# A change to a kernel

A Trainium2 kernel in raw Bass. Each change is traced through the code before it is run; then its result is given, and at the end why.

## The inputs

From the reference program:

~~~python
D_MODEL = 1024
BATCH = 1
SEQ = 512
DEPTH = 1
DEC_BATCH = 8
DEC_SEQ = 4
PAST_LEN = 1024
PAGE_SIZE = 128
HEAD_DIM = 64
FOX_HEADS = 8
DSW_HEADS = 8
FOX_W = FOX_HEADS * HEAD_DIM
DSW_W = DSW_HEADS * HEAD_DIM
DSW_WINDOWS = (128, 512, 2048)
DSW_DILATIONS = (1, 4, 16)
DSW_TAPS = DSW_WINDOWS[0] // DSW_DILATIONS[0] + 1
DSW_MAX_WINDOW = max(DSW_WINDOWS)
FFN_HIDDEN = ((8 * D_MODEL + 3 * 256 - 1) // (3 * 256)) * 256
Q_BLOCK = 128
ROPE_THETA = 10000.0
RMS_EPS = 1e-6
SCALE = HEAD_DIM ** -0.5
FORGET_BIAS_BASE = 2.0
IN_SIZES = (FOX_W, FOX_W, FOX_W, FOX_HEADS, DSW_W, DSW_W, DSW_W, D_MODEL, D_MODEL)
IN_COLS = sum(IN_SIZES)
kernel_name = "fox_dilated_window_hybrid_step"
_drawn_inputs = setup_inputs
def setup_inputs(seed: int = 0) -> dict:
    key = jax.random.key(seed)
    ks = iter(jax.random.split(key, 32))
    f32 = jnp.float32
    def nrm(shape, scale=1.0):
        return scale * jax.random.normal(next(ks), shape, f32)
    n_pages = PAST_LEN // PAGE_SIZE
    n_phys = (5 * DEC_BATCH * n_pages + 3) // 4
    win = min(DSW_MAX_WINDOW, PAST_LEN)
    inp = {}
    inp["x_prompt"] = nrm((BATCH, SEQ, D_MODEL))
    inp["x_sample"] = nrm((DEC_BATCH, DEC_SEQ, D_MODEL))
    inp["cache_k_fox"] = nrm((DEPTH, n_phys, PAGE_SIZE, FOX_HEADS, HEAD_DIM))
    inp["cache_v_fox"] = nrm((DEPTH, n_phys, PAGE_SIZE, FOX_HEADS, HEAD_DIM))
    inp["cache_logf_fox"] = jax.nn.log_sigmoid(
        FORGET_BIAS_BASE + 2.0 * jax.random.uniform(next(ks), (DEPTH, n_phys, PAGE_SIZE, FOX_HEADS), f32)
        + nrm((DEPTH, n_phys, PAGE_SIZE, FOX_HEADS), 0.5))
    inp["state_k_dsw"] = nrm((DEPTH, DEC_BATCH, win, DSW_HEADS, HEAD_DIM))
    inp["state_v_dsw"] = nrm((DEPTH, DEC_BATCH, win, DSW_HEADS, HEAD_DIM))
    inp["page_table"] = jax.random.permutation(next(ks), n_phys)[:DEC_BATCH * n_pages].reshape(
        DEC_BATCH, n_pages).astype(jnp.int32)
    inp["norm1_g"] = 1.0 + nrm((DEPTH, D_MODEL), 0.02)
    inp["w_in"] = nrm((DEPTH, D_MODEL, IN_COLS), D_MODEL ** -0.5)
    inp["b_f"] = FORGET_BIAS_BASE + 2.0 * jax.random.uniform(next(ks), (DEPTH, FOX_HEADS), f32)
    inp["q_norm_fox"] = 1.0 + nrm((DEPTH, HEAD_DIM), 0.02)
    inp["k_norm_fox"] = 1.0 + nrm((DEPTH, HEAD_DIM), 0.02)
    inp["q_norm_dsw"] = 1.0 + nrm((DEPTH, HEAD_DIM), 0.02)
    inp["k_norm_dsw"] = 1.0 + nrm((DEPTH, HEAD_DIM), 0.02)
    inp["w_o_fox"] = nrm((DEPTH, FOX_W, D_MODEL), FOX_W ** -0.5)
    inp["w_o_dsw"] = nrm((DEPTH, DSW_W, D_MODEL), DSW_W ** -0.5)
    inp["w_out"] = nrm((DEPTH, D_MODEL, D_MODEL), D_MODEL ** -0.5)
    inp["norm2_g"] = 1.0 + nrm((DEPTH, D_MODEL), 0.02)
    inp["w_gate"] = nrm((DEPTH, D_MODEL, FFN_HIDDEN), D_MODEL ** -0.5)
    inp["w_up"] = nrm((DEPTH, D_MODEL, FFN_HIDDEN), D_MODEL ** -0.5)
    inp["w_down"] = nrm((DEPTH, FFN_HIDDEN, D_MODEL), FFN_HIDDEN ** -0.5)
    return inp
def setup_inputs(seed=0):
    import zlib
    import numpy as np
    out = dict(_drawn_inputs(seed))
    spreads = {}
    factors = {'cache_logf_fox': 3.939,
     'norm1_g': 2.825,
     'q_norm_fox': 8.0,
     'k_norm_fox': 2.821,
     'q_norm_dsw': 8.0,
     'k_norm_dsw': 3.01,
     'norm2_g': 3.91}
    for name, (base, spread) in spreads.items():
        noise = np.random.default_rng([zlib.crc32(name.encode()), seed]).standard_normal(out[name].shape)
        drawn = base * np.exp(spread * noise) if base else spread * noise
        out[name] = __import__('jax').numpy.asarray(drawn.astype(out[name].dtype))
    for name, factor in factors.items():
        out[name] = (out[name] * factor).astype(out[name].dtype)
    return out
~~~

## The kernel

This version passes the check below. Parts that the changes do not touch are left out, as marked.

~~~python
import concourse.bass as bass
from concourse import mybir
from contextlib import ExitStack
D, TP, DB, DS = 1024, 512, 8, 4
TS = DB * DS
T = TP + TS
HALF = T // 2
KT = D // 128
HD, H = 64, 8
W = H * HD
NPAIR = W // 128
FFN, KF = 2816, 22
# ... lines 13 to 16 left out
PT_ = [128, 128, 128, 128, TS]
FOX, DSW = 0, 1
NCH = [NPG + 1, 6]
NALL = NCH[0] + NCH[1]
NKF = 3
KD = KF // 2
PASSES = ((0, 0), (0, 1), (1, 0))
COL_F, COL_G = 3 * W, 3 * W + H + 3 * W
BLOCKS = [W, 0, 3 * W + H + W, 3 * W + H, 2 * W, 3 * W + H + 2 * W]
C_ID, C_MEAN, C_ONE, C_TRI, C_NTRI, C_LC, C_COS, C_SIN, C_DM, C_FM = 0, 128, 256, 384, 512, 1408, 1920, 2240, 2560, 2584
C_END = 2588
def program(nc, x_prompt, x_sample, cache_k, cache_v, cache_lf, state_k, state_v, page_table, norm1_g, w_in, b_f,
# ... lines 29 to 34 left out
    with ctx:
        ctx.enter_context(nc.allow_non_contiguous_dma(reason="small parameter vectors"))
        names = set()
        def sem(name):
            return ctx.enter_context(nc.semaphore(name))
# ... lines 40 to 48 left out
        def put(shape, at=None, part=128):
            n = 1
            for s in shape:
                n *= s
            if at is None:
                at = cur[0]
                cur[0] += n + -n % 8
            assert at + n <= ARENA, (at, n)
            count[0] += 1
            return shaped(nc.alloc_sbuf_tensor_at(f"buffer{count[0]}", [part, n], f32, offset=arena_at + 4 * at)[:, :], shape)
        def put_r(name, shape, at):
            n = 1
            for s in shape:
                n *= s
            assert at + n <= ARENA, (at, n)
            t = nc.alloc_sbuf_tensor_at(name, [128, n], mybir.dt.float32r, offset=arena_at + 4 * at)
            return shaped(t[:, :], shape)
        cp = put([C_END + 4])
        ident = cp[:, C_ID:C_ID + 128]
        mean1 = cp[:, C_MEAN:C_MEAN + 128]
        ones = cp[:, C_ONE:C_ONE + 128]
        tri = cp[:, C_TRI:C_TRI + 128]
        ntri = cp[:, C_NTRI:C_NTRI + 896]
        logc = cp[:, C_LC:C_LC + 512]
        cosr = cp[:, C_COS:C_COS + 320].rearrange("p (t d) -> p t d", d=64)
        sinr = cp[:, C_SIN:C_SIN + 320].rearrange("p (t d) -> p t d", d=64)
        dmask = cp[:, C_DM:C_DM + 24].rearrange("p (c q) -> p c q", q=4)
        fmask = cp[:, C_FM:C_FM + 4]
        SEL = cur[0]
        sel = put([H, 128], part=8)
        onr = put([W], SEL)
        WDr = put([2, KD, 128], C_TRI)
        epsc = put([1])
        gains = put([4, HD])
        g1 = put([KT])
        g2 = put([KT])
# ... lines 85 to 90 stand in the diff
        lfa = put([5, H])
        negcT = put([TP], part=8)
        Qs = put([2, DB, NPAIR, 2, DS])
        mx = put([4, 1])
        mx2 = put([4, 1])
        negm = put([4, 1])
        rs = put([4, 1])
# ... lines 98 to 105 stand in the diff
        rows = put([4, 5, W], Z + 12288)
# ... lines 107 to 123 stand in the diff
        Vf = put([NCH[0], W], Z + 16896)
        Vd = put([NCH[1], W], Z + 21504)
        Kr = put([5, W], Z + 24576)
        Kx = put([4, W], Z + 2048)
        lfp = put([NCH[0], H], Z + 27136)
        cneg = put([NCH[0], H], Z + 27208)
        mp = put([128], Z + 27280)
        mcol = put([1], Z + 27408)
# ... lines 132 to 139 stand in the diff
        std2 = put([T], Z + 32256)
        tmpM = put([2, T], Z + 32800)
        Hhl = put_r("h_split", [2, KF, T], Z + 8192)
        sg = put([2, T], Z + 32128)
        tmpH = put([T], Z + 33216)
        WSD = put_r("wd_split", [2, 2, KD * 128], Z)
        yT = put([2, T], X2at)
        yst = put([2, 5, 128], X2at + 1088)
        bank = [ctx.enter_context(nc.psum_tensor(f"bank{i}", [128, 512], f32)) for i in range(8)]
# ... lines 149 to 154 left out
        xp_v = x_prompt[0].rearrange("(t p) n -> p t n", p=128)
        xs_v = x_sample.rearrange("b s n -> (b s) n")
        win_v = w_in[0].rearrange("(k p) n -> p k n", p=128)
# ... lines 158 to 163 left out
        lfs_v = lf_s[0]
        wof_v = [w[0].rearrange("(k p) n -> p k n", p=128) for w in (w_o_fox, w_o_dsw)]
        wx_v = w_out[0].rearrange("(k p) n -> p k n", p=128)
        wg_v = [w[0].rearrange("(k p) n -> p k n", p=128) for w in (w_gate, w_up)]
        wd_v = w_down[0].rearrange("(k p) n -> p k n", p=128)
# ... lines 169 to 183 stand in the diff
        st_k = sem("rows_stored")
        st_lf = sem("logf_stored")
        sts = sem("sample_rows_stored")
        cT_ps, cT_sb, cb_ps, cb_sb, nd_ok = sem("cT_in_psum"), sem("cT_ready"), sem("c_in_psum"), sem("negc_ready"), sem("ndiag_ready")
        Qs_ok = sem("Qs_ready")
        s_ps, s_mx, s_nm, p_ok, pt_ps, pt_a, pt_v, o_ps, r_ok, a_ok, at_ps, at_ok = [sem("pa_" + s) for s in (
            "scores", "max_step", "negmax", "probs", "probsT_psum", "probsT_act", "probsT_dve", "out_psum", "recip",
            "out_rows", "outT_psum", "outT_ready")]
        vf_in, l_in, vd_in = [sem(s) for s in ("vfox_in", "lfox_in", "vdsw_in")]
        k_in = [sem(f"keys_in{s}") for s in range(NKF + NCH[1])]
        w_in_ = [sem(f"w_in{s}") for s in range(4)]
        wh_ok, wl_ok, prod_ps, g_ok = sem("w_hi"), sem("w_lo"), sem("product_halves"), sem("gate_copied")
        cc_ps, cc_ok = sem("sc_in_psum"), sem("sc_ready")
        kt_ps, kt_a, kt_v, ktq = sem("skT_psum"), sem("skT_act"), sem("skT_dve"), sem("skT_used")
        sc_ps, s1_ok, mp_ok, mt_ps, m_col, dg_ok, mb_ps, sub_ok, sp_ok, sum_ok, so_ps, ri_ok, on_ok, ot_ps, sat_ok = [sem("sa_" + n) for n in (
            "scores", "biased", "chunk_max", "max_T", "max", "max_diag", "max_bc", "shifted", "probs", "sums", "outputs", "recip", "rows", "rows_T", "outT")]
        cpy = sem("state_copied")
        sg_ok, tg_ok, mt_ok, mh_ok, m_ok = sem("gates_sigmoid"), sem("merge_step"), sem("m_whole"), sem("m_hi"), sem("m_ready")
        h_ok = sem("h_ready")
        sil_ok, gm_ok, ht_ok, hh_ok, hid_ok = sem("ffn_sigmoid"), sem("ffn_gate_mul"), sem("hidden_whole"), sem("hidden_hi"), sem("hidden_ready")
        wd_in = [sem(f"wd_in{s}") for s in range(2)]
# ... lines 205 to 225 stand in the diff
            for n in range(12):
                blk, kh = n // 2, n % 2
# ... lines 228 to 235 stand in the diff
            ring = lambda s: WR[:, s].rearrange("p (k n) -> p k n", n=128)
            def pages(b, first):
                page = [sp.value_load(ptab[0:1, ds(b * NPG + n, 1)], min_val=0, max_val=n_phys - 1) for n in range(NPG)]
                if not first:
                    sp.wait_ge(cc_ps, b)
# ... lines 241 to 245 left out
                sp.dma_start(ring(0), win_v[:, :, ds(COL_G + b * 256, 128)]).then_inc(w_in_[0], 32)
                def keys(ch, src, rows=128):
                    sp.dma_start(key_rows(ch)[0:rows], src).then_inc(k_in[key_slot(ch)], 16)
                for ch in range(NCH[0]):
                    if not (first and ch < NKF):
                        sp.wait_ge(kt_ps, b * NALL + (ch - NKF + 1 if ch >= NKF else ch - 8))
# ... lines 252 to 255 left out
                for n in range(4):
                    if not first:
                        sp.wait_ge(kt_ps, b * NALL - NCH[1] + n + 1)
                    keys(NCH[0] + n, sk_v[ds(b, 1), 512 + 128 * n:640 + 128 * n].rearrange("a g n -> (a g) n"))
                if not first:
                    sp.wait_ge(kt_ps, b * NALL)
# ... lines 262 to 265 left out
                sp.dma_start(ring(1), win_v[:, :, ds(COL_G + b * 256 + 128, 128)]).then_inc(w_in_[1], 32)
# ... lines 267 to 280 left out
            for m in range(8):
                if m < 2:
                    sp.wait_ge(wl_ok, 16 + m - 1)
                elif m < 4:
                    sp.wait_ge(kt_ps, DB * NALL)
# ... lines 286 to 296 left out
            sp.wait_ge(sat_ok, 4 * DB)
            for b in range(5, DB):
                shift(b)
            for n in range(16):
                m, kh = n // 2, n % 2
                if n >= 2:
                    sp.wait_ge(dl_ok, n - 1)
                sp.dma_start(WDr[:, kh], wd_v[:, KD * kh:KD * kh + KD, m * 128:(m + 1) * 128]).then_inc(wd_in[kh], 16)
            sp.wait_ge(cpy, 16 * 2 * DB)
            sp.wait_ge(st_k, 16 * 4)
            sp.wait_ge(st_lf, 16)
            sp.wait_ge(sts, 16 * 5)
        @block.gpsimd
        def _(pool):
            nc.gpsimd.memset(epsc, EPS).then_inc(eps_ok, 1)
# ... lines 312 to 317 stand in the diff
            for blk, out_p, out_s in ((0, kfp_v, kfs_v), (2, kdp_v, kds_v)):
                pool.wait_ge(row_ok, 5 * blk + 5)
                pool.dma_start(out_p, rows[:, blk, 0:4, :]).then_inc(st_k, 16)
                if blk == 0:
                    pool.dma_start(out_s.rearrange("b s n -> (b s) n"), rows[0:TS, blk, 4, :]).then_inc(sts, 16)
                else:
                    pool.dma_start(out_s[:, PAST - DS:PAST, :], rows[0:TS, blk, 4, :]).then_inc(sts, 16)
            for k, out_p, out_s in ((0, vfp_v, vfs_v), (1, vdp_v, vds_v)):
                pool.wait_ge(z_used, 5 * (4 + k) + 5)
                pool.dma_start(out_p, vrows[:, 0:4, k * W:(k + 1) * W]).then_inc(st_k, 16)
                if k == 0:
                    pool.dma_start(out_s.rearrange("b s n -> (b s) n"), vrows[0:TS, 4, k * W:(k + 1) * W]).then_inc(sts, 16)
                else:
                    pool.dma_start(out_s[:, PAST - DS:PAST, :], vrows[0:TS, 4, k * W:(k + 1) * W]).then_inc(sts, 16)
# ... lines 332 to 334 left out
            for k in range(2):
                for j in range(2):
                    nc.gpsimd.tensor_copy(Qs[64 * j:64 * j + 64, k, :, :, j, :],
                                          qkT[64 * j:64 * j + 64, 8 + 4 * k:12 + 4 * k, TP:T].rearrange("p c (b q) -> p b c q", q=DS)).then_inc(Qs_ok, 1)
            pool.wait_ge(Qs_ok, 4)
            for h in range(H):
                pool.wait_ge(cb_sb, h + 1)
                nc.gpsimd.tensor_tensor(ndiag[:, h], negc[:, h].rearrange("p (c n) -> p c n", n=128),
                                        tri.rearrange("p (a n) -> p a n", a=1).to_broadcast([128, 4, 128]), ALU.add).then_inc(nd_ok, 1)
            pool.wait_ge(at_ok, 32)
            nc.gpsimd.memset(mp, 0.0).then_inc(z_init, 1)
            nc.gpsimd.memset(onr, 0.0).then_inc(z_init, 1)
            for t in (Vf, lfp):
# ... lines 348 to 361 stand in the diff
                    nc.scalar.activation(dst[:, hf * HALF:(hf + 1) * HALF], bank[6 + hf][:, 0:HALF], ACT.Sqrt, bias=epsc).then_inc(ok, 1)
            def hi(dst, src, whole, n, done):
                act.wait_ge(whole, n)
                nc.scalar.copy(dst, src).then_inc(done, 1)
            def wq_hi(n):
                act.wait_ge(wq_in[n % 2], 16 * (n // 2) + 16)
# ... lines 368 to 392 stand in the diff
                    nc.scalar.activation(sq[0:P, t % 2, 0:W], rows[0:P, blk, t, :], ACT.Square).then_inc(zs_ok, 1)
                wq_hi(2 * blk + 3)
                act.wait_ge(zs_sum, 5 * blk + 5)
                nc.scalar.activation(ssum[:, blk], ssum[:, blk], ACT.Sqrt, bias=epsc, scale=1.0 / HD).then_inc(zs_std, 1)
# ... lines 397 to 409 stand in the diff
            nc.scalar.copy(negcT[0:8], bank[6][0:8, :]).then_inc(cT_sb, 1)
            for u in range(0, 16, 2):
                blk, c = u // 4, u % 4
                dst = qkT[:, 8 * (blk % 2) + 4 * (blk // 2) + c]
                sc = 1.0 if blk % 2 == 0 else HD ** -0.5
                act.wait_ge(tr_ps, u + 1)
                b0 = 2 * (u % 3)
                nc.scalar.activation(dst[:, 0:TP], bank[b0][:, :], ACT.Copy, scale=sc)
                nc.scalar.activation(dst[:, TP:T], bank[b0 + 1][:, 0:TS], ACT.Copy, scale=sc).then_inc(tr_a, 1)
            act.wait_ge(st_k, 16 * 4)
            act.wait_ge(sts, 16 * 5)
            for h in range(H):
                act.wait_ge(cb_ps, h + 1)
                nc.scalar.copy(negc[:, h], bank[6 + h % 2][:, :]).then_inc(cb_sb, 1)
            def outT(p, i):
                n = 4 * p + i
                act.wait_ge(at_ps, n + 1)
                nc.scalar.copy(AT[:, p // 4, p % 4, i * 128:(i + 1) * 128],
                               bank[6 + i % 2][:, 0:128]).then_inc(at_ok, 1)
            def step(p, u, first=False, last=False):
                if not last:
# ... lines 431 to 433 left out
                    nc.scalar.activation(PP[:, u % 2, 0:N], PP[:, u % 2, 0:N], ACT.Exp, bias=negm[:, u % 4],
                                         accum_out=rs[:, u % 4]).then_inc(p_ok, 1)
                if (u - 1) % 2 == 0 and not (first and u < 1):
                    N = 128 * ((u - 1) // 2 + 1)
                    act.wait_ge(pt_ps, 8 * p + u)
                    nc.scalar.copy(PTs[:, 0, 0:N], bank[2][:, 0:N]).then_inc(pt_a, 1)
# ... lines 440 to 447 left out
            def w_hi(c, s, first=False, gates=False):
# ... lines 449 to 454 left out
                nc.scalar.copy(WS[:, s % 2, 0], WR[:, s]).then_inc(wh_ok, 1)
            def gate(b, s, hf):
                act.wait_ge(prod_ps, 4 * b + 2 * s + hf + 1)
                act.wait_ge(c_in, 16)
                nc.scalar.copy(zg[:, ds(2 * b + s, 1), hf * HALF:(hf + 1) * HALF].rearrange("p a n -> p (a n)"),
                               bank[6 + hf][:, 0:HALF]).then_inc(g_ok, 1)
            act.wait_ge(z_init, 9)
            def keysT(b, ch):
                act.wait_ge(kt_ps, b * NALL + ch + 1)
                nc.scalar.copy(KTs[:, ch % 3], bank[TB[ch % 3]][:, :]).then_inc(kt_a, 1)
            def batch(b, first=False, last=False):
# ... lines 466 to 474 left out
                nc.scalar.activation(S1, S1, ACT.Exp).then_inc(sp_ok, 1)
# ... lines 476 to 483 left out
            for ch in range(0, NALL, 2):
                keysT(0, ch)
            batch(0, first=True)
            with act.Fori(1, DB - 1) as b:
                batch(b)
            batch(DB - 1, last=True)
            w_hi(17, 1)
# ... lines 491 to 498 stand in the diff
                hi(X2[:, 0, m], tmpM[:, m % 2], mt_ok, m + 1, mh_ok)
            for c in range(26, 34):
                w_hi(c, c % 4)
            for m in range(8):
                act.wait_ge(h_ok, m + 1)
                if m >= 2:
                    act.wait_ge(sq2_used, m - 1)
                nc.scalar.activation(sq2[:, m % 2], xT[:, m], ACT.Square).then_inc(sq2_ok, 1)
            stds(sq2_used, std2_ok, std2)
            for k in range(KT):
                hi(X2[:, 0, k], tmpM[:, k % 2], ut_ok, k + 1, uh_ok)
            def d_hi(n):
# ... lines 511 to 516 left out
                nc.scalar.copy(WSD[:, s, 0], WDr[:, s].rearrange("p k n -> p (k n)")).then_inc(dh_ok, 1)
            def silu(m, s, last=False):
# ... lines 519 to 525 left out
                act.wait_ge(c_in, 16)
                nc.scalar.copy(Hhl[:, 0, ds(m, 1)].rearrange("p a n -> p (a n)"), tmpH).then_inc(hh_ok, 1)
# ... lines 528 to 536 left out
            def yrows(m, s, warm):
# ... lines 538 to 540 left out
                nc.scalar.copy(yst[:, s, 0:4, :], bank[4 + 2 * s][:, :].rearrange("p (t n) -> p t n", n=128))
                nc.scalar.copy(yst[0:TS, s, 4, :], bank[5 + 2 * s][0:TS, 0:128]).then_inc(yst_ok, 1)
                act.wait_ge(yst_ok, m + 1)
                act.dma_start(yp_v[:, :, ds(m * 128, 128)], yst[:, s, 0:4, :]).then_inc(y_st[s], 16)
                act.dma_start(ys_v[:, ds(m * 128, 128)], yst[0:TS, s, 4, :]).then_inc(y_st[s], 16)
# ... lines 546 to 549 left out
                if m >= 1:
                    yrows(m - 1, (m - 1) % 2, m >= 3)
            yrows(7, 1, True)
            for s in range(2):
                act.wait_ge(y_st[s], 32 * 4)
# ... lines 555 to 564 stand in the diff
            def scaled(std, rok, ok, g, src, sdt, tmp, whole_ok, hi_ok):
                dve.wait_ge(std, 2)
                V.reciprocal(sdt, sdt).then_inc(rok, 1)
                dve.wait_ge(rok, 1)
                for k in range(KT + 1):
                    if k < KT:
                        if k >= 2:
                            dve.wait_ge(ok, k - 1)
# ... lines 573 to 597 stand in the diff
                    P = PT_[t]
                    dve.wait_ge(zs_ok, 5 * blk + t + 1)
                    V.reduce_sum(ssum[0:P, blk, t, :], sq[0:P, t % 2, 0:W].rearrange("p (h d) -> p h d", d=HD), AX.X).then_inc(zs_sum, 1)
                wq_lo(2 * blk + 3)
                dve.wait_ge(zs_std, blk + 1)
                V.reciprocal(ssum[:, blk], ssum[:, blk]).then_inc(zs_inv, 1)
                dve.wait_ge(zs_inv, blk + 1)
                n = i0
                for t in range(5):
                    P = PT_[t]
                    r = rows[0:P, blk, t, :].rearrange("p (h d) -> p h d", d=HD)
                    inv = ssum[0:P, blk, t, :].rearrange("p (h e) -> p h e", e=1)
                    g = gains[0:P, blk:blk + 1, :]
                    V.tensor_tensor(r, r, inv.to_broadcast([P, H, HD]), ALU.mult).then_inc(row_s, 1)
                    n = n + 1
                    dve.wait_ge(row_s, n)
                    if not rope:
                        V.tensor_tensor(r, r, g.to_broadcast([P, H, HD]), ALU.mult).then_inc(row_ok, 1)
                        continue
                    V.tensor_tensor(r, r, g.to_broadcast([P, H, HD]), ALU.mult).then_inc(row_s, 1)
                    n = n + 1
                    dve.wait_ge(row_s, n)
                    a, bb = [rt[0:P, e].rearrange("p (h d) -> p h d", d=HD) for e in range(2)]
                    V.tensor_tensor(a, r, cosr[0:P, t:t + 1, :].to_broadcast([P, H, HD]), ALU.mult).then_inc(row_s, 1)
                    for e in range(2):
                        V.tensor_tensor(bb[:, :, 32 * e:32 * e + 32], r[:, :, 32 - 32 * e:64 - 32 * e],
                                        sinr[0:P, t:t + 1, 32 * e:32 * e + 32].to_broadcast([P, H, 32]), ALU.mult).then_inc(row_s, 1)
                    n = n + 3
                    dve.wait_ge(row_s, n)
                    V.tensor_tensor(r, a, bb, ALU.add).then_inc(row_ok, 1)
                return n
# ... lines 629 to 634 stand in the diff
                blk, c = u // 4, u % 4
                dst = qkT[:, 8 * (blk % 2) + 4 * (blk // 2) + c]
                sc = 1.0 if blk % 2 == 0 else HD ** -0.5
                dve.wait_ge(tr_ps, u + 1)
                b0 = 2 * (u % 3)
                V.tensor_scalar(dst[:, 0:TP], bank[b0][:, :], sc, None, ALU.mult)
                V.tensor_scalar(dst[:, TP:T], bank[b0 + 1][:, 0:TS], sc, None, ALU.mult).then_inc(tr_v, 1)
            dve.wait_ge(nd_ok, H)
            dve.wait_ge(cb_sb, H)
            def step(p, u, kind, first=False, last=False):
                if not last:
# ... lines 646 to 652 left out
                    if kind == FOX:
                        h = 2 * p + j
                        V.tensor_tensor_reduce(PP[:, u % 2, i * 128:N], bank[u % 2][:, i * 128:N],
                                               ndiag[:, h, i, :],
                                               1.0, NEG, ALU.add, ALU.max, mx[:, e]).then_inc(s_mx, 1)
                        mxs = mxs + 1
                        last_mx = mx
                        if i > 0:
                            dve.wait_ge(s_mx, mxs)
                            V.tensor_tensor_reduce(PP[:, u % 2, 0:i * 128], bank[u % 2][:, 0:i * 128],
                                                   negc[:, h, 0:i * 128],
                                                   1.0, mx[:, e], ALU.add, ALU.max, mx2[:, e]).then_inc(s_mx, 1)
                            mxs = mxs + 1
                            last_mx = mx2
                    else:
                        V.tensor_tensor_reduce(PP[:, u % 2, 0:N], bank[u % 2][:, 0:N], logc[:, (3 - i) * 128:512],
                                               1.0, NEG, ALU.add, ALU.max, mx[:, e]).then_inc(s_mx, 1)
# ... lines 670 to 672 left out
                    V.tensor_scalar(negm[:, e], last_mx[:, e], -1.0, None, ALU.mult).then_inc(s_nm, 1)
# ... lines 674 to 678 left out
                if not (first and u < 2):
                    v = (u - 2) % 8
                    n = 8 * p + u - 2
                    V.reciprocal(rinv[:, v % 4], rs[:, v % 4]).then_inc(r_ok, 1)
# ... lines 683 to 686 left out
                    V.tensor_scalar(Arow[:, (v // 2) % 2, 64 * (v % 2):64 * (v % 2) + 64], bank[4 + v % 2][:, 0:HD], rinv[:, v % 4], None, ALU.mult).then_inc(a_ok, 1)
# ... lines 688 to 693 left out
            part = [slice(0, NCH[0]), slice(NCH[0], NALL)]
            def own(k, j):
                at = 32 * k + DS * j
                return bank[4][64 * j:64 * j + 64, :].rearrange("p (c x) -> p c x", x=128)[:, :, at:at + DS]
            def w_lo(c, s):
                dve.wait_ge(wh_ok, c + 1)
                V.tensor_tensor(WS[:, s % 2, 1], WR[:, s], WS[:, s % 2, 0].bitcast(f32), ALU.subtract).then_inc(wl_ok, 1)
# ... lines 701 to 761 left out
            for m in range(8):
# ... lines 763 to 767 left out
                for k in range(2):
                    for hf in range(2):
                        c = slice(hf * HALF, (hf + 1) * HALF)
                        V.tensor_tensor(tg[:, k, c], zg[:, m + 8 * k, c], bank[b0 + 2 * k + hf][:, 0:HALF], ALU.mult).then_inc(tg_ok, 1)
                w_lo(18 + m, (18 + m) % 4)
                dve.wait_ge(tg_ok, 4 * m + 4)
                V.tensor_tensor(tmpM[:, m % 2], tg[:, 0], tg[:, 1], ALU.add).then_inc(mt_ok, 1)
# ... lines 775 to 786 left out
            dve.wait_ge(h_ok, KT)
            scaled(std2_ok, rstd2_ok, u_ok, g2, xT, std2, tmpM, ut_ok, uh_ok)
            def hidden(m, s, last=False):
                b0, c0 = 4 * s, 32 + 2 * m
                dve.wait_ge(sil_ok, 2 * m + 2)
                for hf in range(2):
                    c = slice(hf * HALF, (hf + 1) * HALF)
                    V.tensor_tensor(sg[:, s, c], sg[:, s, c], bank[b0 + hf][:, 0:HALF], ALU.mult).then_inc(gm_ok, 1)
# ... lines 795 to 803 left out
                V.tensor_tensor(Hhl[:, 1, ds(m, 1)].rearrange("p a n -> p (a n)"), tmpH,
                                Hhl[:, 0, ds(m, 1)].rearrange("p a n -> p (a n)").bitcast(f32), ALU.subtract).then_inc(hid_ok, 1)
# ... lines 806 to 816 left out
            for m in range(8):
# ... lines 818 to 823 left out
                for hf in range(2):
                    c = slice(hf * HALF, (hf + 1) * HALF)
                    i = V.tensor_tensor(yT[:, m % 2, c], xT[:, m, c], bank[2 * (m % 2) + hf][:, 0:HALF], ALU.add)
                i.then_inc(y_ok, 1)
        @block.tensor
        def _(pe):
            mm = nc.tensor.matmul
            def halves(banks, w, src, ks, done, first=True, last=True):
                for hf in range(2):
                    for n, (a, b) in enumerate(PASSES):
                        for e, k in enumerate(ks):
                            x = mm(banks[hf][:, 0:HALF], w(a, e), src[:, b, k, hf * HALF:(hf + 1) * HALF],
                                   start=(first and n == 0 and e == 0), stop=(last and n == 2 and e == len(ks) - 1))
# ... lines 837 to 878 stand in the diff
                i = mm(bank[6][0:8, :], lfx[:, j, :], ntri[:, 384 - 128 * j:896 - 128 * j], start=(j == 0), stop=(j == 3))
            i.then_inc(cT_ps, 1)
            for u in range(16):
                blk, c = u // 4, u % 4
                b0 = 2 * (u % 3)
                if c == 0:
                    pe.wait_ge(row_ok, 5 * blk + 5)
                if u == 0:
                    pe.wait_ge(z_used, 30)
                if u >= 3:
                    pe.wait_ge(tr_v if u % 2 == 0 else tr_a, (u - 3) // 2 + 1)
                for t in range(4):
                    nc.tensor.transpose(bank[b0][:, t * 128:(t + 1) * 128], rows[:, blk, t, c * 128:(c + 1) * 128], ident)
                nc.tensor.transpose(bank[b0 + 1][:, 0:TS], rows[0:TS, blk, 4, c * 128:(c + 1) * 128], ident[0:TS, 0:TS]).then_inc(tr_ps, 1)
            pe.wait_ge(cT_sb, 1)
            for h in range(H):
                if h >= 2:
                    pe.wait_ge(cb_sb, h - 1)
                mm(bank[6 + h % 2][:, :], sel[0:8, h, :], negcT[0:8], start=True, stop=True).then_inc(cb_ps, 1)
# ... lines 898 to 932 left out
            def block_out(p, i, first=False):
# ... lines 934 to 936 left out
                nc.tensor.transpose(bank[6 + i % 2][:, 0:128], Arow[:, i % 2, :], ident).then_inc(at_ps, 1)
# ... lines 938 to 1141 left out
def kernel(**inputs):
# ... lines 1143 to 1147 left out
    cpack, selin = constants()
# ... lines 1149 to 1160 left out
~~~

## The check

Each version is built for the chip and then run in the instruction-level simulator with its race detector on. The run must end, and the outputs must be finite and agree with the reference within bounds. A version can fail by a data race, a semaphore race, a deadlock, NaN or inf, wrong values, a read of memory that it has not written, or a refusal by the build. The simulator fills memory that was never written with NaN and refuses most reads of bytes that still belong to an earlier tile.

## Change 1, to the kernel above

~~~diff
--- before.py
+++ after.py
@@ -85,6 +85,8 @@
         bf = put([H])
         ptab = put([64]).bitcast(i32)
         rstd = put([T])
+        ssq = put([5])
+        rst = put([5])
         ssum = put([4, 5, H])
         lfx = put([5, H])
         lfe = put([5, H])
@@ -98,8 +100,9 @@
         rinv = put([4, 1])
         xT = put([KT, T])
         X2at = cur[0]
-        put([2, KT, T])
-        X2 = put_r("x_split", [2, KT, T], X2at)
+        put([2 * KT * T + 96])
+        X2f = put_r("x_split", [2 * KT * T + 96], X2at)
+        X2 = X2f[:, 0:2 * KT * T].rearrange("p (a k n) -> p a k n", a=2, k=KT)
         Z = cur[0]
         WQ = put([2, 4, W], Z)
         WQs = put_r("wqkv_split", [2, 2, 4, W], Z + 4096)
@@ -107,17 +110,19 @@
         xrow = put([5, D], Z + 12288)
         vrows = put([5, 2 * W], Z + 22528)
         sq = put([2, T], Z + 27648)
+        sqx = put([D], Z + 27648)
         rt = put([2, W], Z + 28736)
         wf = put([KT, H], Z + 29760)
-        wfs = put_r("wf_split", [2, KT, H], Z + 29824)
-        tmpA = put([2, T], Z + 29952)
+        xgs = put([KT, TS], Z + 29824)
+        dgx = put([5, 128], Z + 30080)
+        fT = put([640], Z + 30720, part=8)
         qkT = put([16, T], Z)
         negc = put([H, TP], Z + 12288)
         ndiag = put([H, 4, 128], Z + 16384)
         PP = put([2, TP], Z + 20480)
         PTs = put([2, TP], Z + 21504)
-        Arow = put([2, 128], Z + 27648)
-        AT = put([2, NPAIR, T], Z + 27904)
+        Arow = put([2, 128], Z + 32144)
+        AT = put([2, NPAIR, T], Z + 27792)
         WR = put([4, 1024], Z)
         WS = put_r("w_split", [2, 2, 1024], Z + 4096)
         zg = put([16, T], Z + 8192)
@@ -132,8 +137,8 @@
         dg = put([64], Z + 27416)
         ps_ = put([64], Z + 27480)
         ri = put([1], Z + 27544)
-        KTs = put([3, W], Z + 32256)
-        S1 = put([NALL, 32], Z + 33792)
+        KTs = put([3, W], Z + 32144)
+        S1 = put([NALL, 32], Z + 33680)
         Ahl = put_r("a_split", [2, 2 * NPAIR, T], Z + 16896)
         tg = put([2, T], Z + 25600)
         sq2 = put([2, T], Z + 26688)
@@ -169,15 +174,17 @@
         yp_v = y_p[0].rearrange("(t p) n -> p t n", p=128)
         ys_v = y_s.rearrange("b s n -> (b s) n")
         n_phys = ck_v.shape[0]
-        c_in, x_in, f_in = sem("consts_in"), sem("x_in"), sem("wf_in")
-        xT_ps, xT_sb = sem("xT_in_psum"), sem("xT_ready")
-        sq_ok, sq_used, std_ok, rstd_ok, xn_ok = [sem("n1_" + s) for s in ("squared", "summed", "std", "rstd", "xn_ready")]
+        c_in, p_in, id_in, g_in, f_in = sem("consts_in"), sem("params_in"), sem("ident_in"), sem("norm1_g_in"), sem("wf_in")
+        x_in = [sem(f"x_in{t}") for t in range(5)]
+        xT_ps, xT_sb, xs_ps, xs_ok, xsh_ok = sem("xT_in_psum"), sem("xT_ready"), sem("xsT_in_psum"), sem("xsT_scaled"), sem("xs_hi")
+        ss_ok, std_ok, rst_ok, dgx_ok, rb_ps, rb_ok, xn_ok = [sem("n1_" + s) for s in ("summed", "std", "rstd", "rstd_diag", "rstd_bc_psum", "rstd_bc", "xn_ready")]
+        fT_ps, fT_ok, wfg_ok, pad_ok, zn_ok = sem("fT_in_psum"), sem("fT_copied"), sem("wf_scaled"), sem("pads_zeroed"), sem("gate_normed")
         sq2_ok, sq2_used, std2_ok, rstd2_ok, u_ok = [sem("n2_" + s) for s in ("squared", "summed", "std", "rstd", "u_ready")]
         z_init, eps_ok = sem("zeroed"), sem("eps_laid")
         f_ps, lfx_ok, lfe_ok, lf_ok = sem("f_in_psum"), sem("f_biased"), sem("f_act"), sem("logf_ready")
         wq_in = [sem(f"wqkv_in{s}") for s in range(2)]
-        wqh_ok, wql_ok, wfh_ok, wfl_ok = sem("wqkv_hi"), sem("wqkv_lo"), sem("wf_hi"), sem("wf_lo")
-        xt_ok, xh_ok, ut_ok, uh_ok, ah_ok, al_ok = [sem(n) for n in ("xn_whole", "xn_hi", "u_whole", "u_hi", "a_hi", "a_lo")]
+        wqh_ok, wql_ok = sem("wqkv_hi"), sem("wqkv_lo")
+        xh_ok, ut_ok, uh_ok, ah_ok, al_ok = [sem(n) for n in ("xn_hi", "u_whole", "u_hi", "a_hi", "a_lo")]
         z_ps, z_used = sem("z_in_psum"), sem("z_copied")
         zs_ok, zs_sum, zs_std, zs_inv, row_s, row_ok = [sem("row_" + s) for s in ("squared", "summed", "std", "inverse", "step", "done")]
         tr_ps, tr_a, tr_v = sem("qkT_in_psum"), sem("qkT_copied_act"), sem("qkT_copied_dve")
@@ -205,21 +212,14 @@
         dh_ok, dl_ok = sem("wd_hi"), sem("wd_lo")
         d_ps, y_ok, yt_ps, yst_ok = sem("down_out"), sem("yT_ready"), sem("y_in_psum"), sem("y_rows_ready")
         y_st = [sem(f"y_stored{s}") for s in range(2)]
-        N_CONST = 10
+        N_PARAM = 8
         block = ctx.enter_context(nc.Block())
         @block.sync
         def _(sp):
-            sp.dma_start(cp[:, 0:C_END], cpack).then_inc(c_in, 16)
-            sp.dma_start(xrow[:, 0:4, :], xp_v).then_inc(x_in, 16)
-            sp.dma_start(xrow[0:TS, 4, :], xs_v).then_inc(x_in, 16)
-            sp.dma_start(sel[0:8], selin.rearrange("h (a c) -> h a c", c=128)).then_inc(c_in, 16)
-            sp.dma_start(g1, norm1_g[0].rearrange("(k p) -> p k", p=128)).then_inc(c_in, 16)
-            sp.dma_start(g2, norm2_g[0].rearrange("(k p) -> p k", p=128)).then_inc(c_in, 16)
-            for n, g in enumerate((kn_f, qn_f, kn_d, qn_d)):
-                sp.dma_start(gains[:, n, :], g[0:1, :].to_broadcast([128, HD])).then_inc(c_in, 16)
-            sp.dma_start(bf, b_f[0:1, :].to_broadcast([128, H])).then_inc(c_in, 16)
-            sp.dma_start(ptab[0:1, :], page_table.rearrange("b n -> (b n)").rearrange("(a n) -> a n", a=1)).then_inc(c_in, 16)
-            sp.dma_start(wf, win_v[:, :, COL_F:COL_F + H]).then_inc(f_in, 16)
+            sp.dma_start(ident, cpack[:, C_ID:C_ID + 128]).then_inc(id_in, 16)
+            sp.dma_start(xrow[0:TS, 4, :], xs_v).then_inc(x_in[4], 16)
+            for t in range(4):
+                sp.dma_start(xrow[:, t, :], xp_v[:, t, :]).then_inc(x_in[t], 16)
             def shift(b):
                 sp.dma_start(kds_v[b, 0:PAST - DS], sk_v[b, DS:PAST]).then_inc(cpy, 16)
                 sp.dma_start(vds_v[b, 0:PAST - DS], sv_v[b, DS:PAST]).then_inc(cpy, 16)
@@ -228,8 +228,12 @@
                 if n >= 2:
                     sp.wait_ge(wql_ok, n - 1)
                 sp.dma_start(WQ[:, n % 2], win_v[:, 4 * kh:4 * kh + 4, BLOCKS[blk]:BLOCKS[blk] + W]).then_inc(wq_in[n % 2], 16)
+                if n == 1:
+                    sp.dma_start(cp[:, C_MEAN:C_END], cpack[:, C_MEAN:C_END]).then_inc(c_in, 16)
+                    sp.dma_start(wf, win_v[:, :, COL_F:COL_F + H]).then_inc(f_in, 16)
                 if n % 2 and n >= 3:
                     shift(blk - 1)
+            sp.wait_ge(p_in, 16 * N_PARAM)
             sp.wait_ge(sts, 16 * 5)
             sp.wait_ge(at_ok, 32)
             sp.wait_ge(z_init, 9)
@@ -312,6 +316,15 @@
             nc.gpsimd.memset(Qs, 0.0).then_inc(z_init, 1)
             nc.gpsimd.memset(lfx, 0.0).then_inc(z_init, 1)
             nc.gpsimd.memset(ssum, 1.0).then_inc(z_init, 1)
+            nc.gpsimd.memset(ssq, 1.0).then_inc(pad_ok, 1)
+            nc.gpsimd.memset(X2f[:, 2 * KT * T:].bitcast(f32), 0.0).then_inc(pad_ok, 1)
+            nc.gpsimd.memset(fT[0:8], 0.0).then_inc(pad_ok, 1)
+            pool.dma_start(sel[0:8], selin.rearrange("h (a c) -> h a c", c=128)).then_inc(p_in, 16)
+            for n, g in enumerate((kn_f, qn_f, kn_d, qn_d)):
+                pool.dma_start(gains[:, n, :], g[0:1, :].to_broadcast([128, HD])).then_inc(p_in, 16)
+            pool.dma_start(bf, b_f[0:1, :].to_broadcast([128, H])).then_inc(p_in, 16)
+            pool.dma_start(ptab[0:1, :], page_table.rearrange("b n -> (b n)").rearrange("(a n) -> a n", a=1)).then_inc(p_in, 16)
+            pool.dma_start(g2, norm2_g[0].rearrange("(k p) -> p k", p=128)).then_inc(p_in, 16)
             pool.wait_ge(lf_ok, 3)
             pool.dma_start(lf_p[0, 0].rearrange("(t p) h -> p t h", p=128), lfx[:, 0:4, :]).then_inc(st_lf, 16)
             pool.dma_start(lfs_v.rearrange("b s h -> (b s) h"), lfx[0:TS, 4, :]).then_inc(sts, 16)
@@ -348,14 +361,12 @@
                 nc.gpsimd.memset(t[:, NPG, :], 0.0).then_inc(z_init, 1)
             nc.gpsimd.memset(Vd[:, 5, :], 0.0).then_inc(z_init, 1)
             nc.gpsimd.memset(key_rows(NALL - 1), 0.0).then_inc(z_init, 1)
+            pool.wait_ge(rb_ok, 2)
+            for n in range(16):
+                pool.wait_ge(g_ok, 2 * n + 2)
+                nc.gpsimd.tensor_tensor(zg[:, n, :], zg[:, n, :], rstd, ALU.mult).then_inc(zn_ok, 1)
         @block.scalar
         def _(act):
-            def squares(ok, used, inn, src, dst):
-                for k in range(KT):
-                    act.wait_ge(inn, k + 1)
-                    if k >= 2:
-                        act.wait_ge(used, k - 1)
-                    nc.scalar.activation(dst[:, k % 2], src[:, k], ACT.Square).then_inc(ok, 1)
             def stds(used, ok, dst):
                 act.wait_ge(used, KT)
                 for hf in range(2):
@@ -368,25 +379,48 @@
                 if n >= 2:
                     act.wait_ge(z_ps, 5 * (n - 1))
                 nc.scalar.copy(WQs[:, n % 2, 0], WQ[:, n % 2]).then_inc(wqh_ok, 1)
-            act.wait_ge(c_in, 16 * N_CONST)
+            act.dma_start(g1, norm1_g[0].rearrange("(k p) -> p k", p=128)).then_inc(g_in, 16)
+            act.wait_ge(pad_ok, 1)
+            for n, t in enumerate((4, 0, 1, 2, 3)):
+                P = PT_[t]
+                act.wait_ge(x_in[t], 16)
+                if n:
+                    act.wait_ge(ss_ok, n)
+                nc.scalar.activation(sqx[0:P], xrow[0:P, t, :], ACT.Square, accum_out=ssq[0:P, t:t + 1]).then_inc(ss_ok, 1)
             act.wait_ge(eps_ok, 1)
-            squares(sq_ok, sq_used, xT_sb, xT, sq)
-            stds(sq_used, std_ok, rstd)
-            hi(wfs[:, 0], wf, f_in, 16, wfh_ok)
+            act.wait_ge(ss_ok, 5)
+            nc.scalar.activation(ssq, ssq, ACT.Sqrt, bias=epsc, scale=1.0 / D).then_inc(std_ok, 1)
+            act.wait_ge(g_in, 16)
+            act.wait_ge(xs_ok, 1)
+            nc.scalar.copy(X2[:, 0, :, TP:T], xgs).then_inc(xsh_ok, 1)
             for k in range(KT):
-                hi(X2[:, 0, k], tmpA[:, k % 2], xt_ok, k + 1, xh_ok)
-            wq_hi(0)
+                act.wait_ge(xT_ps, k + 1)
+                nc.scalar.activation(X2[:, 0, k, 0:TP], bank[k][:, :], ACT.Copy, scale=g1[:, k:k + 1]).then_inc(xh_ok, 1)
+                if k == 4:
+                    wq_hi(0)
+            for k in range(KT):
+                nc.scalar.copy(xT[:, k, 0:TP], bank[k][:, :]).then_inc(xT_sb, 1)
             wq_hi(1)
-            act.wait_ge(lfx_ok, 3)
-            nc.scalar.activation(lfe, lfe, ACT.Exp, scale=-1.0).then_inc(lfe_ok, 1)
-            act.wait_ge(lfe_ok, 1)
-            nc.scalar.activation(lfe, lfe, ACT.Ln, bias=1.0).then_inc(lfe_ok, 1)
+            act.wait_ge(rst_ok, 1)
+            def rstd_rows():
+                act.wait_ge(rb_ps, 1)
+                nc.scalar.copy(rstd[:, 0:TP], bank[6][:, :]).then_inc(rb_ok, 1)
+                nc.scalar.copy(rstd[:, TP:T], bank[7][:, 0:TS]).then_inc(rb_ok, 1)
+                act.wait_ge(fT_ps, 1)
+                act.wait_ge(pad_ok, 3)
+                nc.scalar.copy(fT[0:8, 0:TP], bank[5][0:8, :]).then_inc(fT_ok, 1)
+                nc.scalar.copy(fT[0:8, TP:T], bank[7][0:8, TS:2 * TS]).then_inc(fT_ok, 1)
+            def forget_exp():
+                act.wait_ge(lfx_ok, 6)
+                nc.scalar.activation(lfe, lfe, ACT.Exp, scale=-1.0).then_inc(lfe_ok, 1)
+                act.wait_ge(lfe_ok, 1)
+                nc.scalar.activation(lfe, lfe, ACT.Ln, bias=1.0).then_inc(lfe_ok, 1)
             def rows_block(blk):
                 wq_hi(2 * blk + 2)
                 for t in range(5):
                     P = PT_[t]
                     act.wait_ge(z_ps, 10 * blk + 5 + t + 1)
-                    nc.scalar.copy(rows[0:P, blk, t, :], bank[t][128 - P:128, :]).then_inc(z_used, 1)
+                    nc.scalar.activation(rows[0:P, blk, t, :], bank[t][0:P, :], ACT.Copy, scale=rst[0:P, t:t + 1]).then_inc(z_used, 1)
                     act.wait_ge(z_used, 5 * blk + t + 1)
                     if 5 * blk + t >= 2:
                         act.wait_ge(zs_sum, 5 * blk + t - 1)
@@ -397,13 +431,17 @@
             act.wait_ge(z_init, 3)
             for blk in range(4):
                 rows_block(blk)
+                if blk == 0:
+                    rstd_rows()
+                if blk == 2:
+                    forget_exp()
             for k in range(2):
                 if k == 0:
                     wq_hi(10)
                 for t in range(5):
                     P = PT_[t]
                     act.wait_ge(z_ps, 10 * (4 + k) + 5 + t + 1)
-                    nc.scalar.copy(vrows[0:P, t, k * W:(k + 1) * W], bank[t][128 - P:128, :]).then_inc(z_used, 1)
+                    nc.scalar.activation(vrows[0:P, t, k * W:(k + 1) * W], bank[t][0:P, :], ACT.Copy, scale=rst[0:P, t:t + 1]).then_inc(z_used, 1)
                 if k == 0:
                     wq_hi(11)
             act.wait_ge(cT_ps, 1)
@@ -491,8 +529,7 @@
             for k in range(2 * NPAIR):
                 hi(Ahl[:, 0, k], AT[:, k // NPAIR, k % NPAIR], sat_ok, 4 * DB, ah_ok)
             for m in range(8):
-                if m == 0:
-                    act.wait_ge(g_ok, 4 * DB)
+                act.wait_ge(zn_ok, m + 9)
                 nc.scalar.activation(zg[:, m:m + 9:8, :], zg[:, m:m + 9:8, :], ACT.Sigmoid).then_inc(sg_ok, 1)
             for m in range(8):
                 w_hi(18 + m, (18 + m) % 4)
@@ -555,10 +592,6 @@
         @block.vector
         def _(dve):
             V = nc.vector
-            for k in range(KT):
-                dve.wait_ge(xT_ps, k + 1)
-                V.tensor_copy(xT[:, k, 0:TP], bank[2 * (k % 2)][:, :])
-                V.tensor_copy(xT[:, k, TP:T], bank[2 * (k % 2) + 1][:, 0:TS]).then_inc(xT_sb, 1)
             def lo(dst, whole, part, done_hi, n, done):
                 dve.wait_ge(done_hi, n)
                 V.tensor_tensor(dst, whole, part.bitcast(f32), ALU.subtract).then_inc(done, 1)
@@ -573,25 +606,41 @@
                         V.scalar_tensor_tensor(tmp[:, k % 2], src[:, k], g[:, k:k + 1], sdt, ALU.mult, ALU.mult).then_inc(whole_ok, 1)
                     if k >= 1:
                         lo(X2[:, 1, k - 1], tmp[:, (k - 1) % 2], X2[:, 0, k - 1], hi_ok, k, ok)
-            dve.wait_ge(xT_sb, KT)
-            dve.wait_ge(c_in, 16 * N_CONST)
-            lo(wfs[:, 1], wf, wfs[:, 0], wfh_ok, 1, wfl_ok)
-            scaled(std_ok, rstd_ok, xn_ok, g1, xT, rstd, tmpA, xt_ok, xh_ok)
+            dve.wait_ge(g_in, 16)
+            dve.wait_ge(xs_ps, 1)
+            xs_rows = bank[7][:, 0:KT * TS].rearrange("p (k n) -> p k n", n=TS)
+            V.tensor_tensor(xgs, xs_rows, g1.rearrange("p (k e) -> p k e", e=1).to_broadcast([128, KT, TS]), ALU.mult).then_inc(xs_ok, 1)
+            V.tensor_copy(xT[:, :, TP:T], xs_rows).then_inc(xs_ok, 1)
+            dve.wait_ge(xs_ok, 1)
+            lo(X2[:, 1, :, TP:T], xgs, X2[:, 0, :, TP:T], xsh_ok, 1, xn_ok)
+            for k in range(KT):
+                dve.wait_ge(xh_ok, k + 1)
+                V.scalar_tensor_tensor(X2[:, 1, k, 0:TP], bank[k][:, :], g1[:, k:k + 1], X2[:, 0, k, 0:TP].bitcast(f32), ALU.mult, ALU.subtract).then_inc(xn_ok, 1)
             wq_lo = lambda n: lo(WQs[:, n % 2, 1], WQ[:, n % 2], WQs[:, n % 2, 0], wqh_ok, n + 1, wql_ok)
             wq_lo(0)
+            dve.wait_ge(std_ok, 1)
+            V.reciprocal(rst, ssq).then_inc(rst_ok, 1)
+            dve.wait_ge(rst_ok, 1)
+            for t in range(5):
+                V.tensor_scalar(dgx[:, t, :], ident, rst[:, t:t + 1], None, ALU.mult).then_inc(dgx_ok, 1)
             wq_lo(1)
-            dve.wait_ge(f_ps, 1)
+            dve.wait_ge(f_in, 16)
+            V.tensor_tensor(wf, wf, g1.rearrange("p (k e) -> p k e", e=1).to_broadcast([128, KT, H]), ALU.mult).then_inc(wfg_ok, 1)
+            def forget_bias():
+                dve.wait_ge(f_ps, 1)
+                for t in range(5):
+                    P = PT_[t]
+                    V.scalar_tensor_tensor(lfx[0:P, t, :], bank[5][0:P, t * H:(t + 1) * H], rst[0:P, t:t + 1], bf[0:P], ALU.mult, ALU.add).then_inc(lfx_ok, 1)
+                dve.wait_ge(lfx_ok, 5)
+                V.scalar_tensor_tensor(lfe, lfx, -1.0, lfx, ALU.mult, ALU.max).then_inc(lfx_ok, 1)
+                V.tensor_scalar(lfa, lfx, 0.0, None, ALU.min).then_inc(lf_ok, 1)
+            def forget_log():
+                dve.wait_ge(lf_ok, 1)
+                dve.wait_ge(lfe_ok, 2)
+                V.tensor_tensor(lfx, lfa, lfe, ALU.subtract).then_inc(lf_ok, 2)
+            dve.wait_ge(c_in, 16)
+            dve.wait_ge(p_in, 16 * N_PARAM)
             dve.wait_ge(z_init, 3)
-            fp = bank[5][:, 0:40].rearrange("p (t h) -> p t h", h=H)
-            bfb = bf.rearrange("p (a h) -> p a h", a=1)
-            V.tensor_tensor(lfx[:, 0:4], fp[:, 0:4], bfb.to_broadcast([128, 4, H]), ALU.add).then_inc(lfx_ok, 1)
-            V.tensor_tensor(lfx[0:TS, 4], fp[96:128, 4], bf[96:128], ALU.add).then_inc(lfx_ok, 1)
-            dve.wait_ge(lfx_ok, 2)
-            V.scalar_tensor_tensor(lfe, lfx, -1.0, lfx, ALU.mult, ALU.max).then_inc(lfx_ok, 1)
-            V.tensor_scalar(lfa, lfx, 0.0, None, ALU.min).then_inc(lf_ok, 1)
-            dve.wait_ge(lf_ok, 1)
-            dve.wait_ge(lfe_ok, 2)
-            V.tensor_tensor(lfx, lfa, lfe, ALU.subtract).then_inc(lf_ok, 2)
             def norm_block(blk, rope, i0):
                 wq_lo(2 * blk + 2)
                 for t in range(5):
@@ -629,6 +678,10 @@
             n = 0
             for blk in range(4):
                 n = norm_block(blk, blk >= 2, n)
+                if blk == 1:
+                    forget_bias()
+                if blk == 2:
+                    forget_log()
             wq_lo(10)
             wq_lo(11)
             for u in range(1, 16, 2):
@@ -837,42 +890,63 @@
                     if done is not None:
                         x.then_inc(done, 1)
                 return x
-            pe.wait_ge(c_in, 16 * N_CONST)
-            pe.wait_ge(x_in, 32)
+            pe.wait_ge(id_in, 16)
+            pe.wait_ge(x_in[4], 16)
             for k in range(KT):
-                if k >= 2:
-                    pe.wait_ge(xT_sb, k - 1)
-                for t in range(4):
-                    nc.tensor.transpose(bank[2 * (k % 2)][:, t * 128:(t + 1) * 128], xrow[:, t, k * 128:(k + 1) * 128], ident)
-                nc.tensor.transpose(bank[2 * (k % 2) + 1][:, 0:TS], xrow[0:TS, 4, k * 128:(k + 1) * 128], ident[0:TS, 0:TS]).then_inc(xT_ps, 1)
+                i = nc.tensor.transpose(bank[7][:, k * TS:(k + 1) * TS], xrow[0:TS, 4, k * 128:(k + 1) * 128], ident[0:TS, 0:TS])
+            i.then_inc(xs_ps, 1)
+            for t in range(4):
+                pe.wait_ge(x_in[t], 16)
+                for k in range(KT):
+                    if t == 0 and k == 7:
+                        pe.wait_ge(xs_ok, 2)
+                    i = nc.tensor.transpose(bank[k][:, t * 128:(t + 1) * 128], xrow[:, t, k * 128:(k + 1) * 128], ident)
+                    if t == 3:
+                        i.then_inc(xT_ps, 1)
             def mean_square(ok, used, src):
                 for k in range(KT):
                     pe.wait_ge(ok, k + 1)
                     for hf in range(2):
                         i = mm(bank[6 + hf][:, 0:HALF], mean1, src[:, k % 2, hf * HALF:(hf + 1) * HALF], start=(k == 0), stop=(k == KT - 1))
                     i.then_inc(used, 1)
-            mean_square(sq_ok, sq_used, sq)
-            tile = [slice(t * 128, t * 128 + 128) for t in range(4)] + [slice(T - 128, T)]
-            pe.wait_ge(xn_ok, KT)
-            pe.wait_ge(wfl_ok, 1)
-            for t in range(5):
-                for n, (a, b) in enumerate(PASSES):
-                    for k in range(KT):
-                        i = mm(bank[5][:, 8 * t:8 * t + 8], X2[:, a, k, tile[t]], wfs[:, b, k, :], start=(n == 0 and k == 0), stop=(n == 2 and k == KT - 1))
-            i.then_inc(f_ps, 1)
+            def x_tile(a, k, t):
+                at = (a * KT + k) * T + t * 128
+                return X2f[:, at:at + 128]
             def qkv(blk, first):
                 for kh in range(2):
                     pe.wait_ge(wql_ok, 2 * blk + kh + 1)
                     for t in range(5):
                         if not first and kh == 0:
                             pe.wait_ge(z_used, 5 * blk + t - 4)
+                        if first and kh == 0:
+                            pe.wait_ge(xT_sb, t + 1)
+                            pe.wait_ge(xn_ok, 5 if t < 4 else KT + 1)
                         for n, (a, b) in enumerate(PASSES):
                             for k in range(4):
-                                x = mm(bank[t][:, :], X2[:, a, 4 * kh + k, tile[t]], WQs[:, kh, b, k, :],
+                                x = mm(bank[t][:, :], x_tile(a, 4 * kh + k, t), WQs[:, kh, b, k, :],
                                        start=(kh == 0 and n == 0 and k == 0), stop=(kh == 1 and n == 2 and k == 3))
                         x.then_inc(z_ps, 1)
+            pe.wait_ge(pad_ok, 2)
             qkv(0, True)
-            with pe.Fori(1, 6) as blk:
+            pe.wait_ge(xT_sb, KT)
+            pe.wait_ge(c_in, 16)
+            pe.wait_ge(p_in, 16 * N_PARAM)
+            pe.wait_ge(dgx_ok, 5)
+            for t in range(4):
+                mm(bank[6][:, t * 128:(t + 1) * 128], ones, dgx[:, t, :], start=True, stop=True)
+            mm(bank[7][:, 0:TS], ones[0:TS], dgx[0:TS, 4, 0:TS], start=True, stop=True).then_inc(rb_ps, 1)
+            pe.wait_ge(wfg_ok, 1)
+            for k in range(KT):
+                mm(bank[5][0:8, :], wf[:, k, :], xT[:, k, 0:TP], start=(k == 0), stop=(k == KT - 1))
+            for k in range(KT):
+                i = mm(bank[7][0:8, TS:2 * TS], wf[:, k, :], xT[:, k, TP:T], start=(k == 0), stop=(k == KT - 1))
+            i.then_inc(fT_ps, 1)
+            qkv(1, False)
+            pe.wait_ge(fT_ok, 2)
+            for t in range(5):
+                i = nc.tensor.transpose(bank[5][:, t * H:(t + 1) * H], fT[0:8, t * 128:(t + 1) * 128], ident[0:8, 0:8])
+            i.then_inc(f_ps, 1)
+            with pe.Fori(2, 6) as blk:
                 qkv(blk, False)
             pe.wait_ge(lf_ok, 3)
             for j in range(4):
~~~

### Trace

1. Hunks in order.
 - `ssq`, `rst` added; `X2f` gains 96 pad words, and `X2` becomes a view of it.
 - `sqx`, `xgs`, `dgx`, `fT` placed over old norm scratch; `Arow`, `AT`, `KTs`, `S1` moved.
 - Semaphores: `c_in` split into `c_in`, `p_in`, `id_in`, `g_in`; `x_in` one per tile; new `pad_ok`, `ss_ok`, `rb_*`, `fT_*`, `zn_ok`.
 - Sync queue: ident and x first, constants and `wf` at n == 1. GpSimd: pad memsets, parameter DMAs, and at its tail `zg *= rstd`.
 - ScalarE: squares by row, hi part from banks 0-7, row scale by `rst`, `rstd_rows`, `forget_exp`.
 - VectorE: lo part from PSUM, `dgx`, scaled `wf`, forget gate split in two.
 - TensorE: transposes over all 8 banks, `x_tile`, rstd broadcast in banks 6 and 7, forget product in banks 5 and 7.

2. Space. New allocations are 8 + 8 + 96 = 112 words, so Z rises by 112. `AT` is 27792 + 4352 = 32144, where `KTs` starts; `KTs` ends at 33680 and `S1` (15*32 = 480) at 34160, against 34272 before. `tmpM` ends at 33888. The top of the arena is unchanged.

3. Overlaps. Below 32144: `sq` 27648-28736, `rt` to 29760, `wf` to 29824, `xgs` to 30080, `dgx` to 30720, `fT` to 31360; they are disjoint. `AT` covers most of them, but its writes wait `at_ps`, behind the products that used `wf`, `dgx`, `fT` and behind `row_ok` for `rt`. `Arow` shares bytes with `KTs`. Can `KTs` be written early? Keys load after `at_ok` 32, and `at_ok` follows the last `Arow` transpose. Closed.

4. `xrow` (12288-17408) lies under `rows`. The first `rows` write waits `z_ps` 6, after all transposes, and ScalarE's own squares end at `act.wait_ge(ss_ok, 5)`. Closed.

5. DMA counts. `p_in`: sel 1, gains 4, bf, ptab, g2 give 8 = `N_PARAM`. `ptab` is read after `sp.wait_ge(p_in, 16 * N_PARAM)`. `c_in` now totals 16, and the kept `act.wait_ge(c_in, 16)` is still met. VectorE uses ident in `dgx` without its own wait, but `xs_ps` comes from TensorE after `id_in`.

6. Pads. `ssq` is 1.0 everywhere (`pad_ok` 1) before the squares, so tile 4's rows 32-127 stay finite through Sqrt and reciprocal. `fT` columns 544-639 are zeroed, and ScalarE waits `pad_ok` 3 before it writes columns 0-543.

7. `x_tile(a, k, 4)` reads 128 columns from (8a + k)*544 + 512: 32 sample tokens and 96 columns of the next block. For a = 0, k = 7 it reads 4320-4447, running into block a = 1, k = 0. For a = 1, k = 7 it reads 8672-8799, running exactly to the end of the pad. Is everything written? t = 4 waits `xn_ok` 9 (sample plus eight k) and `pad_ok` 2. For t < 4 with kh = 0, k 0-3 need `xn_ok` 5. kh = 1 comes after that t = 4 wait. The garbage lands in output rows 32-127; readers take `bank[t][0:P]`. Closed.

8. The pad memset goes through `.bitcast(f32)` into an f32r tensor. Zero is the same value in both forms; whether a builder check objects to the writer's dtype is not shown, and the Trainium skill does not say.

9. Banks at the start. Samples go to bank 7 columns 0-255; the t = 0, k = 7 transpose waits `xs_ok` 2, after both VectorE reads. `xT_ps` rises per k at t = 3. `qkv(0)` overwrites bank t after `xT_sb` t+1 and `xn_ok` 5 (or 9 for bank 4), so both readers are finished.

10. ScalarE's second loop copies bank k to `xT` while VectorE may still read a bank. Both only read, so no bytes conflict. Could they be in one bank together? No wait forbids it, and the Trainium skill counts read against read as a collision on the chip. ScalarE restarts at bank 0 when VectorE is near bank 7, the stop for `wq_hi(0)` at k == 4 having let VectorE catch up. An overlap is possible in principle, unlikely in time.

11. Bank 7 again. `rb_ps` covers columns 0-31. TensorE next writes `bank[7][0:8, TS:2 * TS]`, after `wfg_ok` and eight products in bank 5, with no wait on `rb_ok`. ScalarE's read of `bank[7][:, 0:TS]` is therefore unordered with that write: same bank and quadrant, disjoint columns. `start` clears only the status bits, not the data, so the values survive. In time, eight fp32 [8 x 512] products separate `rb_ps` from the bank 7 write, and ScalarE arrives after `rows_block(0)`. This is a real bank-level hazard if ordering is judged per bank; by bytes nothing overlaps.

12. Forget path. f = (wf*g1)ᵀ·x, copied to `fT` (`fT_ok` 2), transposed into bank 5 after `qkv(1)`. VectorE adds `bf` after scaling by `rst`, reaching `lfx_ok` 5, then 6; `forget_exp` waits 6. `lf_ok` goes 1, then 3. The later `cT` product and the reuse of bank 5 come after `lf_ok` 3.

13. Deadlock. ScalarE after `rows_block(0)` waits `fT_ps`; TensorE issues it before `qkv(1)` and needs `dgx_ok` 5 and `wfg_ok`, both before VectorE's `norm_block(0)`. TensorE then needs `wql_ok` 3 and 4, made in `norm_block(0)`, and `fT_ok` 2. VectorE's `forget_bias` follows `norm_block(1)`, whose `wq_lo(5)` needs `z_ps` 20, not `f_ps`. `forget_log` follows block 2 on VectorE, `forget_exp` block 2 on ScalarE. No cycle.

14. Arithmetic. Q, K and V rows get `scale=rst[0:P, t:t + 1]` at evacuation. Gates get `rstd` from ones times diag(rst), so each partition holds the row's value. GpSimd waits `g_ok` 2n+2 for slot n; sigmoid of m and m+8 waits `zn_ok` m+9. `rb_ok` 2 guards `rstd`. hi is x*g1 rounded and lo is the same product minus hi. All consumers of the unnormalised X2 are scaled.

15. Operands. Each PSUM tensor operand on VectorE is the only one of its instruction; GpSimd touches SBUF only. The Trainium skill states that ACTIVATE's scale may be a per-partition pointer.

16. Weighing. Values, counts, pads and deadlock close. The riskiest access is ScalarE's read of bank 7 columns 0-31 beside the forget product (step 11), then the shared reads (step 10). Neither shares bytes with a write, and the eight products in bank 5 keep step 11 apart in time. The forecast is a pass, with a PSUM bank conflict as the main alternative.

Verdict before the run: it passes the check (chance of passing: 63 in 100).

### Result

The version failed with a data race.

~~~text
PsumBankConflict: PSUM bank conflict (core 0): DVE READ(bank0) and the earlier Activation READ(bank0) both use PSUM bank 0, partitions 0-31, and nothing orders them: the earlier instruction is Activation instruction #18 and engine DVE is only synchronized with Activation instructions through #9.
Prior Instruction I-933 : ACT TensorCopy out=[dt.float32@buffer25_73_set:[[4352, 128], [1, 512]]] in=[dt.float32@bank0_set:[[512, 128], [1, 512]]]  update:S[xT_ready]++1
Current Instruction I-1974 : DVE TensorScalarPtr wait:S[xn_hi]>=1 out=[dt.float32r@x_split_75_set+4352:[[8800, 128], [1, 512]]] in=[dt.float32@bank0_set:[[512, 128], [1, 512]], dt.float32@buffer7_55_set:[[8, 128], [1, 1]], dt.float32@x_split_75_set:[[8800, 128], [1, 512]]] op0=AluOpType.mult reverse0=False op1=AluOpType.subtract reverse1=False apply_transpose=False is_tensor_scalar_addr=False is_scalar_tensor_tensor=True is_tensor_tensor_scan=False negate_second_output=False  update:S[n1_xn_ready]++1
~~~

## Trying a fix

Step 10 found it: I-933 is ScalarE's `xT` copy of bank 0, and I-1974, released by `xn_hi` >= 1, is VectorE's lo read there. A repair must order these reads; `xn_ok` k + 2 counts that lo part. Step 11's bank 7 pair needs `rb_ok` 2.

~~~diff
--- before.py
+++ after.py
@@ -400,4 +400,5 @@
                     wq_hi(0)
             for k in range(KT):
+                act.wait_ge(xn_ok, k + 2)
                 nc.scalar.copy(xT[:, k, 0:TP], bank[k][:, :]).then_inc(xT_sb, 1)
             wq_hi(1)
@@ -939,4 +940,5 @@
             for k in range(KT):
                 mm(bank[5][0:8, :], wf[:, k, :], xT[:, k, 0:TP], start=(k == 0), stop=(k == KT - 1))
+            pe.wait_ge(rb_ok, 2)
             for k in range(KT):
                 i = mm(bank[7][0:8, TS:2 * TS], wf[:, k, :], xT[:, k, TP:T], start=(k == 0), stop=(k == KT - 1))
~~~

`xn_ok` counts the sample part and then one per k, so k + 2 places each copy after VectorE's read of that bank. VectorE needs only `xh_ok`, already complete, so no cycle arises. TensorE's new wait needs `rows_block(0)` and `rb_ps`, both independent of the later forget product. No space or count changes. The remaining risk is a fault hidden later, in the moved buffers or left-out lines. Chance of passing: 77 in 100.

The patched version passed the check.

The pass confirms the order on banks 0 to 7; `rb_ok` 2 was not tested alone, and nothing ran on a chip. Both waits cure. The `xT` copies no longer overlap VectorE's reads of the same bank, nor `qkv(1)` `rows_block(0)`. "VectorE needs only `xh_ok`" is false: the sample part also waits `g_in`, `xs_ps`, `xs_ok` and `xsh_ok`. For bank 7, `fT_ps` awaited before the `rstd` copies would also serve.

## Why change 1 failed

By the check's message and the rule that step 10 cites, two engines on one bank and quadrant need an order, reads included. Before the change VectorE alone read the transposes, and ScalarE squared `xT` from SBUF. On a chip, not run here, overlapping reads raise `PSUM_COLLISION` and mostly return wrong data, so harm is possible whenever timing makes them meet.

The trace in hindsight. Step 10 reached the exact pair and noted "No wait forbids it", then called the overlap "unlikely in time". Step 16 discarded it because "Neither shares bytes with a write". Step 10 had itself stated that reads collide, so the missing wait was already the failure; bytes and likely timing do not decide an ordering check.

The stop at `wq_hi(0)` gives no order either: that call waits for a DMA, not for VectorE. The message names ScalarE's copy of bank 0 as the earlier access of the pair, so the run does not bear out step 10's picture of VectorE "near bank 7" by then.

Step 11 rightly found a second pair unordered, but weighed it by bytes and time, and step 16 set it aside on time. Eight products do not keep the read ahead of the write when ScalarE reaches it only after `rows_block(0)`. ScalarE's read of `bank[7][:, 0:TS]` and TensorE's write of `bank[7][0:8, TS:2 * TS]` share a bank and a quadrant unordered. No run reported that pair, but the patched version orders it with `pe.wait_ge(rb_ok, 2)` ahead of the second forget product.

To carry over. When a change lets two of TensorE, ScalarE and VectorE access one PSUM bank in the same quadrant, look for an order, by one wait or a chain of waits, between each access of the one and each access of the other, a later second read included; disjoint columns, read-only use and expected timing do not replace it.
